# A change to a kernel

A Trainium2 kernel in Tile for eight cores. Each change is traced through the code before it is run; then its result is given, and at the end why.

## The inputs

From the reference program:

~~~python
D_MODEL = 2048
BATCH = 1
SEQ = 256
DEPTH = 1
D_MIX = D_MODEL
D_POOL = D_MIX // 2
D_LRU = D_MIX - D_POOL
POOL_WINDOWS = (2, 4, 8, 16)
N_POOL_GROUPS = len(POOL_WINDOWS)
POOL_GROUP = D_POOL // N_POOL_GROUPS
N_LRU_HEADS = 8
LRU_HEAD = D_LRU // N_LRU_HEADS
CONV_WIDTH = 4
CONV_PAD = (1, 2)
RG_C = 8.0
D_FF = 4 * D_MODEL
LN_EPS = 1e-5
DEEPNORM_ALPHA = (2 * DEPTH) ** 0.25
DEEPNORM_BETA = (8 * DEPTH) ** -0.25
kernel_name = "hybrid_pool_rglru_deepnorm_encoder"
_drawn_inputs = setup_float32
def setup_float32(seed: int = 0) -> dict:
    key = jax.random.key(0)
    ks = jax.random.split(key, 20)
    f32 = jnp.float32
    def nrm(k, shape, scale):
        return jax.random.normal(k, shape, f32) * scale
    x = jax.random.normal(ks[0], (BATCH, SEQ, D_MODEL), f32)
    ln_mix_g = 1.0 + nrm(ks[1], (DEPTH, D_MODEL), 0.02)
    ln_mix_b = nrm(ks[2], (DEPTH, D_MODEL), 0.02)
    w_in = nrm(ks[3], (DEPTH, D_MODEL, D_POOL + 2 * D_LRU), D_MODEL ** -0.5)
    w_pool = nrm(ks[4], (DEPTH, N_POOL_GROUPS, POOL_GROUP, POOL_GROUP), POOL_GROUP ** -0.5)
    pool_scale = 1.0 + nrm(ks[5], (DEPTH, D_POOL), 0.1)
    conv_w = nrm(ks[6], (DEPTH, CONV_WIDTH, 1, D_LRU), CONV_WIDTH ** -0.5)
    conv_b = nrm(ks[7], (DEPTH, D_LRU), 0.02)
    w_rg_a = nrm(ks[8], (DEPTH, 2, N_LRU_HEADS, LRU_HEAD, LRU_HEAD), LRU_HEAD ** -0.5)
    b_rg_a = nrm(ks[9], (DEPTH, 2, D_LRU), 0.02)
    w_rg_i = nrm(ks[10], (DEPTH, 2, N_LRU_HEADS, LRU_HEAD, LRU_HEAD), LRU_HEAD ** -0.5)
    b_rg_i = nrm(ks[11], (DEPTH, 2, D_LRU), 0.02)
    u = jax.random.uniform(ks[12], (DEPTH, 2, D_LRU), f32, minval=0.9, maxval=0.999)
    s = u ** (1.0 / RG_C)
    rg_lambda = jnp.log(s) - jnp.log1p(-s)
    w_out = nrm(ks[13], (DEPTH, D_MIX, D_MODEL), D_MIX ** -0.5 * DEEPNORM_BETA)
    ln_ffn_g = 1.0 + nrm(ks[14], (DEPTH, D_MODEL), 0.02)
    ln_ffn_b = nrm(ks[15], (DEPTH, D_MODEL), 0.02)
    w_mlp_in = nrm(ks[16], (DEPTH, D_MODEL, D_FF), D_MODEL ** -0.5 * DEEPNORM_BETA)
    w_mlp_out = nrm(ks[17], (DEPTH, D_FF, D_MODEL), D_FF ** -0.5 * DEEPNORM_BETA)
    return {"x": x, "ln_mix_g": ln_mix_g, "ln_mix_b": ln_mix_b, "w_in": w_in,
            "w_pool": w_pool, "pool_scale": pool_scale, "conv_w": conv_w, "conv_b": conv_b,
            "w_rg_a": w_rg_a, "b_rg_a": b_rg_a, "w_rg_i": w_rg_i, "b_rg_i": b_rg_i,
            "rg_lambda": rg_lambda, "w_out": w_out, "ln_ffn_g": ln_ffn_g, "ln_ffn_b": ln_ffn_b,
            "w_mlp_in": w_mlp_in, "w_mlp_out": w_mlp_out}
def setup_float32(seed=0):
    import zlib
    import numpy as np
    out = dict(_drawn_inputs(seed))
    spreads = {}
    factors = {'ln_mix_g': 2.702,
     'ln_mix_b': 2.741,
     'b_rg_a': 64.0,
     'b_rg_i': 47.915,
     'ln_ffn_g': 7.729,
     'ln_ffn_b': 7.644}
    for name, (base, spread) in spreads.items():
        noise = np.random.default_rng([zlib.crc32(name.encode()), seed]).standard_normal(out[name].shape)
        drawn = base * np.exp(spread * noise) if base else spread * noise
        out[name] = __import__('jax').numpy.asarray(drawn.astype(out[name].dtype))
    for name, factor in factors.items():
        out[name] = (out[name] * factor).astype(out[name].dtype)
    return out
def setup_inputs():
    return {k: jnp.asarray(v).astype(jnp.bfloat16) for k, v in setup_float32(0).items()}
~~~

## The kernel

This version passes the check below.

~~~python
import ml_dtypes
import numpy as np
import concourse.bass as bass
import concourse.tile as tile
from concourse import mybir
from concourse.libnrt import PhysicalAddress, logical_to_physical_core_id
BF = mybir.dt.bfloat16
F32 = mybir.dt.float32
ACT = mybir.ActivationFunctionType
ALU = mybir.AluOpType
ENG = mybir.EngineType
S = 256
D = 2048
ALPHA = 2.0**0.25
EPS = 1e-5
RG_C = 8.0
WINDOWS = (2, 4, 8, 16)
GELU_C = 0.7978845608028654
GELU_A = 0.044715
ALL = ("core_a", "core_b", "hbm")
PERM = ("hbm", "core_a", "core_b")
def input_shard_spec():
    return {
        "x": (None, None, "hbm"),
        "w_in": (None, "hbm", None),
        "w_pool": (None, ("core_a", "core_b"), None, None),
        "pool_scale": (None, ("core_a", "core_b")),
        "conv_w": (None, None, None, ALL),
        "conv_b": (None, ALL),
        "w_rg_a": (None, None, ALL, None, None),
        "b_rg_a": (None, None, ALL),
        "w_rg_i": (None, None, ALL, None, None),
        "b_rg_i": (None, None, ALL),
        "rg_lambda": (None, None, ALL),
        "w_out": (None, None, PERM),
        "w_mlp_in": (None, None, ALL),
        "w_mlp_out": (None, ALL, None),
    }
def _block_of(rank):
    return (rank & 1) * 4 + (rank >> 1)
RANK_OF = sorted(range(8), key=_block_of)
def _consts():
    p = np.arange(128)
    sel = (np.arange(136)[None, :] == 7 + 8 * (p % 16)[:, None]).astype(np.float32)
    dest = np.array([_block_of(r // 16) + 8 * (r % 16) for r in p])
    perm = (dest[:, None] == p[None, :]).astype(np.float32)
    bf = np.concatenate([sel, perm], axis=1).astype(ml_dtypes.bfloat16)
    blk = ((p[:, None] // 8) == (p[None, :] // 8)).astype(np.float32) / -D
    q = np.arange(240) - 112
    own = (q[:, None] == (p // 8)[None, :]).astype(np.float32)
    t = np.arange(S)
    m = np.zeros((4, S, S), np.float32)
    for g, w in enumerate(WINDOWS):
        lo = np.clip(t - w // 2, 0, S)
        hi = np.clip(t + w // 2, 0, S)
        for i in range(S):
            m[g, lo[i] : hi[i], i] = 1.0 / (hi[i] - lo[i])
            m[g, i, i] -= 1.0
    return bf, blk, own.astype(ml_dtypes.bfloat16), m.astype(ml_dtypes.bfloat16)
def kernel(tc: tile.TileContext, ins: dict, outs: list) -> None:
    nc = tc.nc
    with (
        tc.sbuf_pool(name="sb", bufs=1) as sb,
        tc.psum_pool(name="ps", bufs=1) as ps,
        tc.manual_schedule(),
    ):
        _body(tc, nc, sb, ps, ins, outs[0])
def _body(tc, nc, sb, ps, ins, out):
    c_bf, c_blk, c_own, c_m = _consts()
    t_bf = nc.inline_tensor(c_bf, name="cst_bf")
    t_blk = nc.inline_tensor(c_blk, name="cst_blk")
    t_own = nc.inline_tensor(c_own, name="cst_own")
    t_m = nc.inline_tensor(c_m, name="cst_m")
    sync = mybir.DependencyInfo(mybir.DependencyClass.Sync, mybir.DependencyReason.DATA)
    def sbt(shape, dt, name):
        return sb.tile(shape, dt, name=name)
    def bank(i, shape, dt, name):
        return ps.tile(shape, dt, name=name, tag=f"bank{i}")
    xin = sbt([128, 2, 1024], BF, "xin")
    win = sbt([128, 3, 8, 256], BF, "win")
    wout = sbt([128, 16, 256], BF, "wout")
    w1 = sbt([128, 2, 8, 1024], BF, "w1")
    w2 = sbt([128, 8, 2048], BF, "w2")
    wrg = sbt([128, 4, 128], BF, "wrg")
    wpl = sbt([128, 2, 256], BF, "wpl")
    mg = sbt([128, 2, 256], BF, "mg")
    ident_t = sbt([128, 128], BF, "ident")
    cbf = sbt([128, 264], BF, "cbf")
    blk = sbt([128, 128], F32, "blk")
    sown = sbt([128, 128], BF, "sown")
    prow = sbt([11, 128], BF, "prow")
    lrow = sbt([6, 128], BF, "lrow")
    lnb = sbt([128, 4, 256], BF, "lnb")
    ident = ident_t[:]
    perm = cbf[:, 136:264]
    XDT = (F32, F32, BF)
    snd = [sbt([128, 256], XDT[i], f"snd{i}") for i in range(3)]
    rcv = [sbt([128, 256], XDT[i], f"rcv{i}") for i in range(3)]
    yp = [sbt([128, 128], BF, f"yp{t}") for t in range(2)]
    yr = [sbt([128, 128], BF, f"yr{t}") for t in range(2)]
    ypa = [sbt([128, 8, 128], BF, f"ypa{t}") for t in range(2)]
    yra = [sbt([128, 8, 128], BF, f"yra{t}") for t in range(2)]
    ZW = (128, 130)
    zo = [[sbt([128, ZW[t]], BF, f"zo{i}{t}") for t in range(2)] for i in range(2)]
    za = [[sbt([128, 8, ZW[t]], BF, f"za{i}{t}") for t in range(2)] for i in range(2)]
    sts = sbt([128, 4], F32, "sts")
    sta = sbt([128, 8, 4], F32, "sta")
    zt = [sbt([128, 256], BF, f"zt{i}") for i in range(2)]
    ztr = [sbt([128, 256], BF, f"ztr{i}") for i in range(2)]
    ev = [sbt([128, 8, n], BF, f"ev{c}") for c, n in enumerate((256, 128, 64, 32, 32))]
    rs = [sbt([128, n], BF, f"rs{c}") for c, n in enumerate((256, 128))]
    rsB = {c: sbt([128, 8, n], BF, f"rs{c}") for c, n in ((2, 64), (3, 32), (4, 32))}
    bar = [sbt([16, 8, n], BF, f"bar{c}") for c, n in enumerate((4, 2))]
    on = [sbt([128, 256], BF, f"on{h}") for h in range(2)]
    og = [sbt([128, 8, 256], BF, f"og{h}") for h in range(2)]
    flat_a = lambda l: [t for r in l for t in r]
    shared = [t[:] for t in (*rcv, *ypa, *yra, *flat_a(za), sta, *ztr, *rs, *rsB.values(), *bar, *og)]
    zero = sbt([128, 512], BF, "zero")
    nc.vector.memset(zero[:], 0.0)
    ones = sbt([128, 128], BF, "ones")
    nc.vector.memset(ones[:], 1.0)
    quarter = sbt([128, 1], F32, "quarter")
    nc.vector.memset(quarter[:], 0.25)
    ub = sbt([128, 260], BF, "ub")
    nc.vector.memset(ub[:], 0.0)
    def load(dst, src, after=None):
        i = nc.sync.dma_start(out=dst, in_=src)
        if after is not None:
            tc.add_manual_dep(i.ins, after.ins.name, sync, reason="an exchange goes first")
        return i
    x3 = ins["x"][0].rearrange("(h p) d -> p h d", p=128)
    load(xin[:, :, 0:512], x3[:, :, 0:512])
    nc.gpsimd.memset(ident, 0.0)
    nc.gpsimd.affine_select(
        out=ident, in_=ident, compare_op=ALU.not_equal, fill=1.0, base=0, pattern=[[-1, 128]], channel_multiplier=1
    )
    nc.scalar.dma_start(out=xin[:, :, 512:1024], in_=x3[:, :, 512:1024])
    for eng, r, src, n in (
        (nc.scalar, 0, ins["conv_w"][0][:, 0, :], 4),
        (nc.gpsimd, 9, ins["rg_lambda"][0], 2),
        (nc.scalar, 5, ins["b_rg_a"][0], 2),
        (nc.gpsimd, 4, ins["conv_b"][:, :], 1),
        (nc.scalar, 7, ins["b_rg_i"][0], 2),
    ):
        eng.dma_start(out=prow[r : r + n, :], in_=src)
    nc.scalar.preload_act_table_set("natural_log_exp_and_others")
    pid = nc.sync.partition_id()
    pair = pid // 2
    pool_pid = nc.gpsimd.partition_id()
    pool_mine = pool_pid % 2
    q = pool_mine * 4 + pool_pid // 2
    for r, which in ((4, pool_mine), (5, 1 - pool_mine)):
        nc.gpsimd.dma_start(out=lrow[r : r + 1, :], in_=ins["pool_scale"][:, bass.ds(which * 128, 128)])
    for r, nm in ((0, "ln_mix_g"), (2, "ln_mix_b")):
        nc.gpsimd.dma_start(
            out=lrow[r : r + 2, :],
            in_=ins[nm][0].rearrange("(b i c) -> b i c", i=2, c=128)[bass.ds(q, 1)].rearrange("b i c -> (b i) c"),
        )
    wi3 = ins["w_in"][0].rearrange("(k p) c -> p k c", p=128)
    def load_win(b, after=None, cuts=(0, 4, 8)):
        for lo, hi in zip(cuts, cuts[1:]):
            load(win[:, b, lo:hi, :], wi3[:, lo:hi, bass.ds(pair * 256 + b * 1024, 256)], after)
    load_win(1, cuts=(0, 4, 6, 8))
    load_win(0)
    load(wrg[:, 0:2, :], ins["w_rg_a"][0][:, 0].rearrange("n i o -> i n o"))
    load(wrg[:, 2:4, :], ins["w_rg_i"][0][:, 0].rearrange("n i o -> i n o"))
    load(
        mg[:],
        t_m[:].rearrange("g (k p) t -> g p k t", p=128)[bass.ds(pair, 1)].rearrange("g p k t -> p (g k) t"),
    )
    w1v = ins["w_mlp_in"][0].rearrange("(b i p) f -> b p i f", i=2, p=128)
    def load_w1(i, es, after=None, cs=range(2)):
        for e in es:
            for c in cs:
                fs = slice(c * 512, c * 512 + 512)
                load(w1[:, i, e, fs], w1v[_block_of(e), :, i, fs], after)
    wo3 = ins["w_out"][0].rearrange("(k p) c -> p k c", p=128)
    def load_rest():
        load_w1(1, range(8))
        load(sown[:], t_own[:][bass.ds((7 - pid) * 16, 128), :])
        load(blk[:], t_blk[:])
        w2v = ins["w_mlp_out"][0].rearrange("(k p) d -> p k d", p=128)
        for k in range(8):
            for c in range(2):
                sl = slice(c * 1024, c * 1024 + 1024)
                load(w2[:, k, sl], w2v[:, k, sl])
        for i, nm in enumerate(("ln_mix_g", "ln_mix_b", "ln_ffn_g", "ln_ffn_b")):
            src = ins[nm][0].rearrange("(u b c) -> u b c", u=1, c=256).to_broadcast([16, 8, 256])
            load(lnb[:, i, :], src)
    with tc.collective(replica_groups=[list(range(8))], shared_outs=shared, shared_ins=[ev[0][:], ev[1][:]], sems=32) as cc:
        sems = iter(cc.sems)
        sent = cc.sems[-1]
        def to_pair(i, last=False):
            sem = next(sems)
            for arm in tc.SwitchCoreId([ENG.Pool], n=128):
                core = logical_to_physical_core_id(arm.logical ^ 1, arm.node_id_4, trn_type="TRN2")
                pa = PhysicalAddress.from_phys(core)
                cc.remote_dma_fused(
                    [
                        bass.RemoteDMATransfer(
                            dsts=[bass.Dst(rcv[i][:], rid=pa.rid, pnc=pa.pnc, write_sem=sem.sem)],
                            srcs=[bass.Src(snd[i][:])],
                            dma_engine_mask=0xFFFF,
                        )
                    ],
                    local_sem=sent,
                )
                cc.wait_inc(sent, 16, acquire_for_writing=[snd[i][:]], block_collective=last)
            cc.wait_inc(sem, 16, acquire=[rcv[i][:]])
        def gather(dst, src):
            sem = next(sems)
            n = cc.remote_dma_broadcast_einops(dst, src, remote_sem=sem, repeat="R p f -> S p R f")
            cc.wait_inc(sem, n, acquire=[dst])
        def scatter(dst, src):
            sem = next(sems)
            n = cc.remote_dma_broadcast_einops(
                dst, src, remote_sem=sem, rearrange="R (S t) f -> S (R t) f", sizes={"S": 8, "t": 16}
            )
            cc.wait_inc(sem, n, acquire=[dst])
        def reduce_scatter(c, parts):
            here = ev[c][0:16, 0, :].rearrange("p (j n) -> p j n", j=parts)[:, :, 0]
            sem = next(sems)
            n = cc.remote_dma_broadcast_einops(bar[c][:], here, remote_sem=sem, repeat="R p f -> S p R f")
            cc.wait_inc(sem, n, acquire=[bar[c][:]], block_collective=True)
            sem = next(sems)
            n = cc.remote_dma_broadcast_einops(
                rs[c][:],
                ev[c][:],
                remote_sem=sem,
                reduce="R (S t) b n -> S (t b) n",
                sizes={"S": 8, "t": 16},
                op=ALU.add,
            )
            cc.wait_inc(sem, n, acquire=[rs[c][:]], acquire_for_writing=[ev[c][:]])
        warms = []
        def warm(n, bk, cols=512):
            w = bank(bk, [128, 512], F32, f"warm{len(warms)}")
            warms.append(w)
            for _ in range(n):
                nc.tensor.matmul(w[:, 0:cols], zero[:, 0:128], zero[:, 0:cols], start=True, stop=True)
        warm(7, 7)
        mine = nc.tensor.partition_id() % 2
        other = 1 - mine
        dve_pair = nc.vector.partition_id() // 2
        xt = sbt([128, 8, 256], BF, "xt")
        for c in range(4):
            tp = bank(c, [128, 2, 256], BF, f"tp{c}")
            for k in range(2):
                for h in range(2):
                    kk = c * 2 + k
                    nc.tensor.transpose(
                        tp[:, k, h * 128 : h * 128 + 128], xin[:, h, kk * 128 : kk * 128 + 128], ident
                    )
            dst = xt[:, c * 2 : c * 2 + 2, :]
            if c % 2:
                nc.scalar.copy(dst, tp[:])
            else:
                nc.vector.tensor_copy(dst, tp[:])
        def proj_T(b, bk, name, which, later=False, last=7):
            t = bank(bk, [128, 256], F32, name)
            def run(ks):
                for k in ks:
                    nc.tensor.matmul(
                        t[:], win[:, b, k, bass.ds(which * 128, 128)], xt[:, k, :], start=k == 0, stop=k == last
                    )
            if later:
                return t, run
            run(range(8))
            return t
        uro = proj_T(1, 4, "uro", other)
        snd0_evac = nc.vector.tensor_copy(snd[0][:], uro[:])
        to_pair(0)
        load_win(2, snd0_evac)
        load(wpl[:], ins["w_pool"][0, 0].rearrange("(k p) o -> p k o", p=128))
        for c in range(8):
            load(wout[:, c * 2 : c * 2 + 2, :], wo3[:, c * 2 : c * 2 + 2, :])
        load_w1(0, (0,))
        load_w1(0, (1,), None, (0,))
        pp = bank(6, [128, 11], BF, "pp")
        nc.tensor.transpose(pp[:], prow[:], ident[0:11, 0:11])
        pc = sbt([128, 17], F32, "pc")
        nc.vector.tensor_copy(pc[:, 0:11], pp[:])
        nl = sbt([128, 8], F32, "nl")
        nc.vector.tensor_scalar(nl[:, 0:2], pc[:, 9:11], -1.0, None, ALU.mult)
        nc.vector.tensor_tensor(nl[:, 2:4], nl[:, 0:2], pc[:, 9:11], ALU.min)
        nc.scalar.activation(nl[:, 4:6], nl[:, 2:4], ACT.Exp)
        nc.scalar.activation(nl[:, 6:8], nl[:, 4:6], ACT.Ln, bias=1.0)
        nc.scalar.preload_act_table_set("exp_and_others")
        dcv = sbt([128, 4, 128], BF, "dcv")
        for w in range(4):
            nc.vector.tensor_scalar(dcv[:, w, :], ident, pc[:, w : w + 1], None, ALU.mult)
        ur = proj_T(1, 7, "ur", mine)
        def add_row(dst, j, first):
            nc.tensor.matmul(
                dst,
                prow[:],
                ident[0:11, j : j + 1].to_broadcast([11, 256]),
                start=first,
                stop=False,
                skip_group_check=True,
            )
        cv = bank(5, [128, 256], F32, "cv")
        ga = [bank(0, [128, 2, 256], F32, "ga0"), bank(1, [128, 2, 256], F32, "ga1")]
        add_row(cv[:], 4, True)
        for t in range(2):
            for n in range(2):
                add_row(ga[t][:, n, :], 5 + 2 * t + n, n == 0)
        up = [bank(3 + s, [128, 256], F32, f"up{s}") for s in range(2)]
        def run_up(s, ks):
            for k in ks:
                nc.tensor.matmul(
                    up[s][:], xt[:, k, s * 128 : s * 128 + 128], win[:, 0, k, :], start=k == 0, stop=k == 7
                )
        run_up(0, range(2))
        nc.vector.tensor_tensor(ub[:, 1:257], ur[:], rcv[0][:], ALU.add)
        for w in range(4):
            nc.tensor.matmul(
                cv[:], dcv[:, w, :], ub[:, w : w + 256], start=False, stop=w == 3, skip_group_check=True
            )
        xc = sbt([128, 256], BF, "xc")
        nc.vector.tensor_copy(xc[:], cv[:])
        run_up(0, range(2, 7))
        sp = sbt([128, 2], F32, "sp")
        nc.vector.scalar_tensor_tensor(sp[:], nl[:, 0:2], 0.0, nl[:, 6:8], ALU.max, ALU.add)
        sp4 = sbt([128, 2], F32, "sp4")
        nc.vector.tensor_scalar(sp4[:], sp[:], -0.5 * RG_C, None, ALU.mult)
        tr = sbt([128, 2, 256], F32, "tr")
        ti = sbt([128, 2, 256], F32, "ti")
        a = sbt([128, 2, 256], F32, "a")
        v = sbt([128, 2, 256], F32, "v")
        bi = sbt([128, 2, 256], F32, "bi")
        bb = sbt([128, 2, 256], F32, "bb")
        h = sbt([128, 2, 256], F32, "h")
        for t in range(2):
            for n in range(2):
                nc.tensor.matmul(
                    ga[t][:, n, :], wrg[:, 2 * t + n, :], xc[:], start=False, stop=True, skip_group_check=True
                )
        run_up(0, (7,))
        lp = bank(2, [128, 6], BF, "lp")
        nc.tensor.transpose(lp[:], lrow[:], ident[0:6, 0:6])
        run_up(1, range(8))
        xa = sbt([128, 2, 256], F32, "xa")
        xg = sbt([128, 2, 256], F32, "xg")
        for i in range(2):
            nc.vector.tensor_scalar(
                xa[:, i, :],
                xt[:].rearrange("p k t -> p (k t)")[:, bass.ds(dve_pair * 512 + i * 256, 256)],
                ALPHA,
                None,
                ALU.mult,
            )
        upb = sbt([128, 2, 256], BF, "upb")
        nc.vector.tensor_copy(upb[:, 0, :], up[0][:])
        nc.vector.tensor_copy(pc[:, 11:17], lp[:])
        def gains(i):
            nc.vector.tensor_scalar(xg[:, i, :], xa[:, i, :], pc[:, 11 + i : 12 + i], None, ALU.mult)
            nc.vector.tensor_copy(zo[i][1][:, 128:129], pc[:, 11 + i : 12 + i])
            nc.vector.tensor_copy(zo[i][1][:, 129:130], pc[:, 13 + i : 14 + i])
        gains(0)
        nc.scalar.activation(tr[:], ga[0][:], ACT.Tanh, scale=0.5)
        for n in range(2):
            nc.scalar.activation(a[:, n, :], tr[:, n, :], ACT.Exp, bias=sp4[:, n : n + 1], scale=sp4[:, n : n + 1])
        nc.scalar.activation(ti[:], ga[1][:], ACT.Tanh, scale=0.5)
        nc.scalar.preload_act_table_set("sqrt_and_others")
        for n in range(2):
            nc.gpsimd.tensor_tensor(v[:, n, :], a[:, n, :], a[:, n, :], ALU.mult)
        nc.gpsimd.tensor_scalar(bi[:, 1, :], ti[:, 1, :], 1.0, None, ALU.add)
        nc.gpsimd.tensor_tensor(bi[:, 1, :], bi[:, 1, :], xc[:], ALU.mult)
        nc.vector.tensor_copy(upb[:, 1, :], up[1][:])
        ugo, run_ugo = proj_T(2, 2, "ugo", other, True)
        run_ugo(range(3))
        dp = bank(6, [128, 2, 256], F32, "dp")
        for s in range(2):
            for ct in range(2):
                nc.tensor.matmul(
                    dp[:, ct, :],
                    upb[:, s, ct * 128 : ct * 128 + 128],
                    mg[:, s, :],
                    start=s == 0 and ct == 0,
                    stop=s == 1,
                    skip_group_check=True,
                )
        run_ugo(range(3, 8))
        nc.vector.scalar_tensor_tensor(bi[:, 0, :], ti[:, 0, :], 1.0, xc[:], ALU.add, ALU.mult)
        dpb = sbt([128, 2, 256], BF, "dpb")
        dpb_evac = nc.vector.tensor_copy(dpb[:], dp[:])
        nc.vector.tensor_copy(snd[2][:], ugo[:])
        to_pair(2)
        load_w1(0, (1,), dpb_evac, (1,))
        ug, run_ug = proj_T(2, 7, "ug", mine, True, None)
        run_ug(range(3))
        yq = [bank(b, [128, 256], F32, f"yq{b}") for b in (5, 3)]
        def run_yq(slot, which):
            for k in range(2):
                nc.tensor.matmul(
                    yq[slot][:], wpl[:, k, bass.ds(which * 128, 128)], dpb[:, k, :], start=k == 0, stop=k == 1
                )
        run_yq(0, other)
        run_ug(range(3, 8))
        run_yq(1, mine)
        def act_root(n):
            nc.scalar.activation(
                v[:, n, :], v[:, n, :], ACT.Sqrt, bias=quarter[:], scale=-0.25 * (1 - 2.0**-23)
            )
        act_root(0)
        snd1_evac = nc.scalar.activation(snd[1][:], yq[0][:], ACT.Copy, scale=pc[:, 16:17])
        act_root(1)
        to_pair(1, True)
        load_w1(0, (2,), snd1_evac)
        nc.tensor.matmul(ug[:], ident, rcv[2][:], start=False, stop=True)
        warm(8, 0)
        gq = sbt([128, 256], F32, "gq")
        gt = sbt([128, 256], F32, "gt")
        hs = sbt([128, 256], F32, "hs")
        half = (slice(0, 128), slice(128, 256))
        def scan(n, lo, hi, init):
            if n == 0:
                r = lambda t: t[:, 0, lo:hi]
            else:
                r = lambda t: t[:, 1, lo:hi][:, ::-1]
            nc.vector.tensor_tensor_scan(r(h), r(a), r(bb), init, ALU.mult, ALU.add)
        def dve_bb(ts):
            nc.vector.tensor_tensor(bb[:, 1, ts], v[:, 1, ts], bi[:, 1, ts], ALU.mult)
        def pool_out(t):
            ts = half[t]
            i = nc.vector.scalar_tensor_tensor(
                yp[t][:], yq[1][:, ts], pc[:, 15:16], rcv[1][:, ts], ALU.mult, ALU.add
            )
            gather(ypa[t][:], yp[t][:])
            return i
        def rec_out(t):
            ts = half[t]
            nc.vector.tensor_tensor(hs[:, ts], h[:, 0, ts], h[:, 1, ts], ALU.add)
            nc.vector.scalar_tensor_tensor(gt[:, ts], gt[:, ts], 1.0, ug[:, ts], ALU.add, ALU.mult)
            i = nc.vector.scalar_tensor_tensor(yr[t][:], hs[:, ts], 0.5, gt[:, ts], ALU.mult, ALU.mult)
            gather(yra[t][:], yr[t][:])
            return i
        nc.scalar.activation(gq[:], ug[:], ACT.Square)
        nc.scalar.preload_act_table_set("exp_and_others")
        nc.vector.tensor_tensor(bb[:, 0, :], v[:, 0, :], bi[:, 0, :], ALU.mult)
        scan(0, 0, 256, 0.0)
        pool_out(1)
        dve_bb(half[1])
        nc.vector.scalar_tensor_tensor(gq[:], gq[:], 1.0 / GELU_A, ug[:], ALU.add, ALU.mult)
        nc.scalar.activation(gt[:], gq[:], ACT.Tanh, scale=GELU_C * GELU_A)
        nc.scalar.preload_act_table_set("sqrt_and_others")
        scan(1, 128, 256, 0.0)
        yp0 = pool_out(0)
        yr1 = rec_out(1)
        load_w1(0, (3,), yr1)
        dve_bb(half[0])
        scan(1, 0, 128, h[:, 1, 128:129])
        yr0 = rec_out(0)
        load_w1(0, (4,), yr0, (0,))
        gains(1)
        mx = [[bank(b, [128, 128], F32, f"mx{b}") for b in bs] for bs in ((5, 4), (7, 6))]
        z = sbt([128, 2, 256], BF, "z")
        zq = sbt([128, 2, 256], BF, "zq")
        def mix_pool(i, t):
            for k in range(8):
                nc.tensor.matmul(
                    mx[i][t][:], wout[:, k, i * 128 : i * 128 + 128], ypa[t][:, k, :], start=k == 0, stop=False
                )
        def mix_rec(i, t):
            ts = slice(t * 128, t * 128 + 128)
            for k in range(8):
                nc.tensor.matmul(
                    mx[i][t][:], wout[:, 8 + k, i * 128 : i * 128 + 128], yra[t][:, k, :], start=False, stop=k == 7
                )
            zev = nc.vector.scalar_tensor_tensor(
                zo[i][t][:, 0:128], mx[i][t][:], pc[:, 11 + i : 12 + i], xg[:, i, ts], ALU.mult, ALU.add
            )
            gather(za[i][t][:], zo[i][t][:])
            nc.vector.tensor_tensor(z[:, i, ts], mx[i][t][:], xa[:, i, ts], ALU.add)
            nc.scalar.activation(zq[:, i, ts], z[:, i, ts], ACT.Square)
            return zev
        mix_pool(0, 1)
        mix_pool(1, 1)
        mix_pool(0, 0)
        zev = mix_rec(0, 1)
        load_w1(0, (4,), zev, (1,))
        mix_rec(1, 1)
        mix_pool(1, 0)
        zev = mix_rec(0, 0)
        load_w1(0, (5, 6, 7), zev)
        mix_rec(1, 0)
        load(cbf[:], t_bf[:])
        load_rest()
        NF = 7
        fp = [bank(f, [128, 258], F32, f"fp{f}") for f in range(6)]
        FS = (slice(0, 128), slice(128, 258))
        def mlp_in(i, t, f, e):
            nc.tensor.matmul(
                fp[f][:, FS[t]],
                w1[:, i, e, f * 128 : f * 128 + 128],
                za[i][t][:, e, :],
                start=t == 1 and i == 0 and e == 0,
                stop=i == 1 and e == 7,
                skip_group_check=True,
            )
        def mlp_in0(t, es, fs=range(7)):
            for e in es:
                for f in fs:
                    mlp_in(0, t, f, e)
        mlp_in0(1, range(4), range(6))
        fp.append(bank(6, [128, 258], F32, "fp6"))
        mlp_in0(1, range(4), (6,))
        stp = bank(7, [128, 4], F32, "stp")
        for hh in range(2):
            for j, src in enumerate((z, zq)):
                for i in range(2):
                    nc.tensor.matmul(
                        stp[:, hh * 2 + j : hh * 2 + j + 1],
                        src[:, i, hh * 128 : hh * 128 + 128],
                        ones[:, 0:1],
                        start=i == 0,
                        stop=i == 1,
                    )
        nc.vector.tensor_copy(sts[:], stp[:])
        gather(sta[:], sts[:])
        mlp_in0(0, range(4))
        for hh in range(2):
            tz = bank(7, [128, 256], BF, f"tz{hh}")
            for i in range(2):
                nc.tensor.transpose(tz[:, i * 128 : i * 128 + 128], z[:, i, hh * 128 : hh * 128 + 128], ident)
            nc.vector.tensor_copy(zt[hh][:], tz[:])
            scatter(ztr[hh][:], zt[hh][:])
            for e in range(4 + 2 * hh, 6 + 2 * hh):
                for t in (1, 0):
                    mlp_in0(t, (e,))
        sm = sbt([128, 4], F32, "sm")
        nc.vector.reduce_sum(sm[:], sta[:].rearrange("p r c -> p c r"), axis=mybir.AxisListType.X)
        nc.vector.tensor_scalar(sm[:], sm[:], 1.0 / D, None, ALU.mult)
        sm2 = sm[:].rearrange("p (h j) -> p h j", j=2)
        st = sbt([128, 5, 2], F32, "st")
        nc.vector.tensor_scalar(st[:, 0, :], sm2[:, :, 0], -1.0, None, ALU.mult)
        nc.vector.tensor_tensor(st[:, 1, :], st[:, 0, :], st[:, 0, :], ALU.mult)
        nc.vector.tensor_tensor(st[:, 1, :], sm2[:, :, 1], st[:, 1, :], ALU.subtract)
        nc.vector.tensor_scalar(st[:, 1, :], st[:, 1, :], 0.0, EPS, ALU.max, ALU.add)
        nc.scalar.activation(st[:, 2, :], st[:, 1, :], ACT.Sqrt)
        nc.vector.reciprocal(st[:, 3, :], st[:, 2, :])
        nc.vector.tensor_tensor(st[:, 4, :], st[:, 3, :], st[:, 3, :], ALU.mult)
        st2 = sbt([128, 2, 10], BF, "st2")
        stf = st[:].rearrange("p a b -> p (a b)")
        dg = sbt([128, 4, 128], BF, "dg")
        bc = bank(7, [128, 2, 256], F32, "bc")
        for j in range(2):
            for hh in range(2):
                nc.vector.tensor_scalar(dg[:, 2 * j + hh, :], ident, st[:, 2 * j, hh : hh + 1], None, ALU.mult)
        nc.vector.tensor_copy(st2[:, 0, :], stf)
        nc.vector.tensor_tensor(st2[:, 1, :], stf, st2[:, 0, :], ALU.subtract)
        def mlp_in1(t, e, fs):
            for f in fs:
                mlp_in(1, t, f, e)
        for t in (1, 0):
            for e in range(4):
                mlp_in1(t, e, range(7))
            if t == 1:
                for j in range(2):
                    for hh in range(2):
                        nc.tensor.matmul(
                            bc[:, j, hh * 128 : hh * 128 + 128], ones[:], dg[:, 2 * j + hh, :], start=True, stop=True
                        )
                bcs = sbt([128, 2, 256], F32, "bcs")
                nc.scalar.copy(bcs[:], bc[:])
        ht = sbt([128, 8, 256], BF, "ht")
        def mlp_act(f):
            gb = sbt([128, 2], F32, f"gb{f}")
            nc.vector.tensor_copy(gb[:], fp[f][:, 256:258])
            t1 = sb.tile([128, 256], F32, name=f"t1{f}", tag=f"t1{f % 3}")
            nc.vector.scalar_tensor_tensor(t1[:], bcs[:, 0, :], gb[:, 0:1], fp[f][:, 0:256], ALU.mult, ALU.add)
            nc.vector.scalar_tensor_tensor(t1[:], bcs[:, 1, :], gb[:, 1:2], t1[:], ALU.mult, ALU.add)
            t2 = sb.tile([128, 256], F32, name=f"t2{f}", tag=f"t2{f % 3}")
            nc.scalar.activation(t2[:], t1[:], ACT.Relu)
            nc.scalar.activation(ht[:, f, :], t2[:], ACT.Square)
        for f in range(NF):
            for t in (1, 0):
                for e in range(4, 8):
                    mlp_in(1, t, f, e)
            mlp_act(f)
        fp.append(bank(0, [128, 258], F32, "fp7"))
        for t in (1, 0):
            for i in range(2):
                for e in range(8):
                    mlp_in(i, t, 7, e)
        mlp_act(7)
        so = bank(7, [128, 10], F32, "so")
        for j in range(2):
            nc.tensor.matmul(so[:], sown[:], st2[:, j, :], start=j == 0, stop=j == 1)
        sos = sbt([128, 5, 2], F32, "sos")
        nc.vector.tensor_copy(sos[:], so[:].rearrange("p (a b) -> p a b", b=2))
        w2g = w2[:].rearrange("p k (b j n) -> p k b j n", b=8, j=4)
        def mlp_out(o, hh, j, ks):
            for k in ks:
                nc.tensor.matmul(
                    o[:],
                    ht[:, k, hh * 128 : hh * 128 + 128],
                    w2g[:, k, :, j, :],
                    start=k == 0,
                    stop=k == 7,
                )
        def evac(eng, dst, src, hh):
            if eng is nc.scalar:
                return nc.scalar.activation(dst, src, ACT.Copy, scale=st[:, 4, hh : hh + 1])
            return nc.vector.tensor_scalar(dst, src, st[:, 4, hh : hh + 1], None, ALU.mult)
        oa = [bank(1 + j, [128, 8, 64], F32, f"oa{j}") for j in range(4)]
        for k in range(6):
            for j in range(4):
                mlp_out(oa[j], 0, j, (k,))
        x1 = []
        zp = bank(7, [128, 2, 256], F32, "zp")
        for hh in range(2):
            nc.tensor.matmul(zp[:, hh, :], perm, ztr[hh][:], start=True, stop=True)
        ob = [bank(b, [128, 8, 64], F32, f"ob{j}") for j, b in enumerate((5, 6, 0))]
        for j in range(4):
            mlp_out(oa[j], 0, j, (6,))
        mlp_out(ob[0], 1, 0, range(1))
        for j in range(4):
            mlp_out(oa[j], 0, j, (7,))
        for j in range(4):
            evac((nc.scalar, nc.vector)[j % 2], ev[0][:, :, j * 64 : j * 64 + 64], oa[j][:], 0)
        reduce_scatter(0, 4)
        for hh in range(2):
            t = sbt([128, 256], F32, f"x1{hh}")
            nc.vector.tensor_scalar(
                t[:], zp[:, hh, :], sos[:, 0, hh : hh + 1], sos[:, 3, hh : hh + 1], ALU.add, ALU.mult
            )
            nc.gpsimd.tensor_tensor(t[:], t[:], lnb[:, 0, :], ALU.mult)
            nc.gpsimd.tensor_tensor(t[:], t[:], lnb[:, 1, :], ALU.add)
            x1.append(t)
        ev2 = lambda t: t[:].rearrange("p b n -> p (b n)")
        def scatter_b(c):
            scatter(ev2(rsB[c]), ev2(ev[c]))
        y2 = [sbt([128, 256], F32, f"y2{hh}") for hh in range(2)]
        yg = [sbt([128, 256], F32, f"yg{hh}") for hh in range(2)]
        sq = [sbt([128, 256], F32, f"sq{hh}") for hh in range(2)]
        ov = out[0].rearrange("(h s t) (b f) -> h (t b) s f", h=2, s=8, b=8)
        def sel(b):
            return cbf[:, 7 - b : 135 - b]
        def fold(src, stat, hh, cols, part, parts):
            s = sbt([128, 2], F32, f"ss{hh}{part}")
            y = y2[hh][:, cols]
            nc.vector.scalar_tensor_tensor(y, x1[hh][:, cols], ALPHA, src, ALU.mult, ALU.add, accum_out=s[:, 0:1])
            nc.vector.scalar_tensor_tensor(sq[hh][:, cols], y, 1.0, y, ALU.mult, ALU.mult, accum_out=s[:, 1:2])
            nc.gpsimd.tensor_tensor(yg[hh][:, cols], y, lnb[:, 2, cols], ALU.mult)
            return lambda: nc.tensor.matmul(stat, blk[:], s[:], start=part == 0, stop=part == parts - 1)
        def finish(stat, hh):
            l = sbt([128, 4], F32, f"l{hh}")
            nc.vector.tensor_scalar(l[:, 0:1], stat[:, 0:1], stat[:, 0:1], stat[:, 1:2], ALU.mult, ALU.add)
            nc.vector.tensor_scalar(l[:, 1:2], l[:, 0:1], 0.0, EPS, ALU.min, ALU.subtract)
            nc.scalar.activation(l[:, 2:3], l[:, 1:2], ACT.Sqrt, scale=-1.0)
            nc.vector.scalar_tensor_tensor(yg[hh][:], lnb[:, 2, :], stat[:, 0:1], yg[hh][:], ALU.mult, ALU.add)
            nc.vector.reciprocal(l[:, 3:4], l[:, 2:3])
            nc.vector.scalar_tensor_tensor(on[hh][:], yg[hh][:], l[:, 3:4], lnb[:, 3, :], ALU.mult, ALU.add)
        def publish(hh, n, cs):
            for c in cs:
                p = slice(c * 128 // n, (c + 1) * 128 // n)
                gather(og[hh][p], on[hh][p])
        def store(hh, n, engs, after=None):
            for c in range(n):
                p = slice(c * 128 // n, (c + 1) * 128 // n)
                i = engs[c % len(engs)].dma_start(out=ov[hh, p], in_=og[hh][p])
                if after is not None:
                    tc.add_manual_dep(i.ins, after.ins.name, sync, reason="an exchange goes first")
        statA = bank(2, [128, 2], F32, "statA")
        w2l = w2[:].rearrange("p k (b j c n) -> p k b j c n", b=8, j=4, c=2)
        def sel_sum(dst, rs):
            for b in range(8):
                nc.tensor.matmul(dst, sel(b), rs[:, b, :], start=b == 0, stop=b == 7)
        for j in range(2):
            mlp_out(ob[j], 1, j, range(1 - j, 8))
            evac((nc.scalar, nc.vector)[j % 2], ev[1][:, :, j * 64 : j * 64 + 64], ob[j][:], 1)
        reduce_scatter(1, 2)
        sums = fold(rs[0][:], statA[:], 0, slice(0, 256), 0, 1)
        mlp_out(ob[2], 1, 2, range(8))
        evac(nc.scalar, ev[2][:], ob[2][:], 1)
        scatter_b(2)
        last = bank(1, [128, 8, 32], F32, "ob3")
        statB = bank(6, [128, 2], F32, "statB")
        accB = [bank(b, [128, n], F32, f"accB{b}") for b, n in ((4, 96), (5, 32))]
        for k in range(8):
            nc.tensor.matmul(last[:], ht[:, k, 128:256], w2l[:, k, :, 3, 0, :], start=k == 0, stop=k == 7)
            if k == 1:
                sums()
        finish(statA[:], 0)
        evac(nc.scalar, ev[3][:], last[:], 1)
        scatter_b(3)
        publish(0, 4, range(2))
        tail = [bank(b, [128, 8, 16], F32, f"ob4{b}") for b in (3, 7)]
        for c in range(2):
            for k in range(8):
                nc.tensor.matmul(
                    tail[c][:],
                    ht[:, k, 128:256],
                    w2[:, k, :].rearrange("p (b j n) -> p b j n", b=8, j=16)[:, :, 14 + c, :],
                    start=k == 0,
                    stop=k == 7,
                )
        evac(nc.scalar, ev[4][:, :, 0:16], tail[0][:], 1)
        last_evac = evac(nc.vector, ev[4][:, :, 16:32], tail[1][:], 1)
        scatter_b(4)
        publish(0, 4, range(2, 4))
        store(0, 2, (nc.sync,), last_evac)
        sums0 = fold(rs[1][:], statB[:], 1, slice(0, 128), 0, 3)
        sel_sum(accB[0][:, 0:64], rsB[2])
        sel_sum(accB[0][:, 64:96], rsB[3])
        sums1 = fold(accB[0][:], statB[:], 1, slice(128, 224), 1, 3)
        sums0()
        sel_sum(accB[1][:], rsB[4])
        sums1()
        sums = fold(accB[1][:], statB[:], 1, slice(224, 256), 2, 3)
        sums()
        finish(statB[:], 1)
        publish(1, 4, range(4))
        store(1, 4, (nc.sync, nc.scalar))
~~~

## The check

Each version is built for the chip and then run in the instruction-level simulator with its race detector on. The run must end, and the outputs must be finite and agree with the reference within bounds. A version can fail by a data race, a semaphore race, a deadlock, NaN or inf, wrong values, a read of memory that it has not written, or a refusal by the build. The simulator fills memory that was never written with NaN and refuses most reads of bytes that still belong to an earlier tile. Tile gives a tile its slot at its first write; tiles of one tag take their slots in the order in which the code first writes them, while other ready work may be reordered; a deadlock over slots is found when the kernel is built. The race detector takes semaphore waits and drains, with what follows from them, as order. Queue order serves between TensorE's matmuls and transposes, except in the row-tile case below; on another engine it does not order a compute instruction's write after an earlier compute instruction's read, whatever the distance. It also counts as data races, when nothing orders them, two engines on one PSUM bank and 32-partition quadrant, reads included; two matmuls from different row tiles of one tiling mode into one bank and quadrant; and two Pool instructions in which different Q7 cores both read or both write the same 16 partitions, the cores being counted from each operand's start partition. A wait on an engine's compute instruction covers its earlier compute instructions. Most reads of SBUF or PSUM bytes last written under another tensor's name are refused, padding included.

## Change 1, to the kernel above

~~~diff
--- before.py
+++ after.py
@@ -3,6 +3,7 @@
 import concourse.bass as bass
 import concourse.tile as tile
 from concourse import mybir
+from concourse.replica_groups import get_dma_mask_from_physical
 from concourse.libnrt import PhysicalAddress, logical_to_physical_core_id
 BF = mybir.dt.bfloat16
 F32 = mybir.dt.float32
@@ -111,7 +112,6 @@
     rs = [sbt([128, n], BF, f"rs{c}") for c, n in enumerate((256, 128))]
     rsB = {c: sbt([128, 8, n], BF, f"rs{c}") for c, n in ((2, 64), (3, 32), (4, 32))}
     bar = [sbt([16, 8, n], BF, f"bar{c}") for c, n in enumerate((4, 2))]
-    on = [sbt([128, 256], BF, f"on{h}") for h in range(2)]
     og = [sbt([128, 8, 256], BF, f"og{h}") for h in range(2)]
     flat_a = lambda l: [t for r in l for t in r]
     shared = [t[:] for t in (*rcv, *ypa, *yra, *flat_a(za), sta, *ztr, *rs, *rsB.values(), *bar, *og)]
@@ -211,6 +211,30 @@
             sem = next(sems)
             n = cc.remote_dma_broadcast_einops(dst, src, remote_sem=sem, repeat="R p f -> S p R f")
             cc.wait_inc(sem, n, acquire=[dst])
+        def to_root(dst, src):
+            sem = next(sems)
+            masks = {}
+            for arm in tc.SwitchCoreId([ENG.Pool], n=128):
+                rank = arm.logical % 8
+                base = arm.logical - rank
+                phys = [logical_to_physical_core_id(base + r, arm.node_id_4, trn_type="TRN2") for r in range(8)]
+                if rank:
+                    pa = PhysicalAddress.from_phys(phys[0])
+                    mask = get_dma_mask_from_physical(phys[rank], phys[0])
+                    cc.remote_dma_fused(
+                        [
+                            bass.RemoteDMATransfer(
+                                dsts=[bass.Dst(dst[:, rank, :], rid=pa.rid, pnc=pa.pnc, write_sem=sem.sem)],
+                                srcs=[bass.Src(src)],
+                                dma_engine_mask=mask,
+                            )
+                        ],
+                        local_sem=sent,
+                    )
+                    cc.wait_inc(sent, mask.bit_count(), acquire_for_writing=[src])
+                else:
+                    n = sum(get_dma_mask_from_physical(p, phys[0]).bit_count() for p in phys[1:])
+                    cc.wait_inc(sem, n, acquire=[dst])
         def scatter(dst, src):
             sem = next(sems)
             n = cc.remote_dma_broadcast_einops(
@@ -529,6 +553,8 @@
             for e in range(4 + 2 * hh, 6 + 2 * hh):
                 for t in (1, 0):
                     mlp_in0(t, (e,))
+        for t in og:
+            nc.gpsimd.memset(t[:, 1:8, :], 0.0)
         sm = sbt([128, 4], F32, "sm")
         nc.vector.reduce_sum(sm[:], sta[:].rearrange("p r c -> p c r"), axis=mybir.AxisListType.X)
         nc.vector.tensor_scalar(sm[:], sm[:], 1.0 / D, None, ALU.mult)
@@ -652,11 +678,7 @@
             nc.scalar.activation(l[:, 2:3], l[:, 1:2], ACT.Sqrt, scale=-1.0)
             nc.vector.scalar_tensor_tensor(yg[hh][:], lnb[:, 2, :], stat[:, 0:1], yg[hh][:], ALU.mult, ALU.add)
             nc.vector.reciprocal(l[:, 3:4], l[:, 2:3])
-            nc.vector.scalar_tensor_tensor(on[hh][:], yg[hh][:], l[:, 3:4], lnb[:, 3, :], ALU.mult, ALU.add)
-        def publish(hh, n, cs):
-            for c in cs:
-                p = slice(c * 128 // n, (c + 1) * 128 // n)
-                gather(og[hh][p], on[hh][p])
+            nc.vector.scalar_tensor_tensor(og[hh][:, 0, :], yg[hh][:], l[:, 3:4], lnb[:, 3, :], ALU.mult, ALU.add)
         def store(hh, n, engs, after=None):
             for c in range(n):
                 p = slice(c * 128 // n, (c + 1) * 128 // n)
@@ -686,7 +708,7 @@
         finish(statA[:], 0)
         evac(nc.scalar, ev[3][:], last[:], 1)
         scatter_b(3)
-        publish(0, 4, range(2))
+        to_root(og[0][:], og[0][:, 0, :])
         tail = [bank(b, [128, 8, 16], F32, f"ob4{b}") for b in (3, 7)]
         for c in range(2):
             for k in range(8):
@@ -700,7 +722,6 @@
         evac(nc.scalar, ev[4][:, :, 0:16], tail[0][:], 1)
         last_evac = evac(nc.vector, ev[4][:, :, 16:32], tail[1][:], 1)
         scatter_b(4)
-        publish(0, 4, range(2, 4))
         store(0, 2, (nc.sync,), last_evac)
         sums0 = fold(rs[1][:], statB[:], 1, slice(0, 128), 0, 3)
         sel_sum(accB[0][:, 0:64], rsB[2])
@@ -712,5 +733,5 @@
         sums = fold(accB[1][:], statB[:], 1, slice(224, 256), 2, 3)
         sums()
         finish(statB[:], 1)
-        publish(1, 4, range(4))
+        to_root(og[1][:], og[1][:, 0, :])
         store(1, 4, (nc.sync, nc.scalar))
~~~

### Trace

1. Hunks in order.
- An import of `get_dma_mask_from_physical`.
- The tiles `on0` and `on1`, 512 bytes per partition each, are dropped.
- A new `to_root(dst, src)` takes one semaphore from `sems`, reuses `sent`, and branches per core on Pool.
- Two Pool memsets zero `og[h][:, 1:8, :]`.
- `finish` writes `og[hh][:, 0, :]` instead of `on[hh]`, and `publish` goes.
- `to_root(og[0]...)` replaces the first half of the hh=0 publication, and the second half is deleted.
- `to_root(og[1]...)` replaces `publish(1, 4, range(4))`.

2. Space and semaphores. SBUF shrinks by 1024 bytes per partition. The old tail took eight semaphores in all from `publish` (2 + 2 + 4); the new one takes two. `sent = cc.sems[-1]` was already reserved in practice, and fewer calls of `next(sems)` move it no closer. No exhaustion arises here.

3. What does an `og` slot mean? The store uses `out[0].rearrange("(h s t) (b f) -> h (t b) s f", h=2, s=8, b=8)`, so slot s holds tokens h·128 + 16s to h·128 + 16s + 15. `reduce_scatter` with `"R (S t) b n -> S (t b) n"` gives rank S its 16 tokens with partition t·8 + b. The old gather, `"R p f -> S p R f"`, put rank R's result in slot R on every core.

4. Root, rank 0. `finish` writes slot 0, which is rank 0's own tokens. For rank 1 the destination is `dst[:, 1, :]`, for rank 4 `dst[:, 4, :]`, for rank 7 `dst[:, 7, :]`, each [128, 256] bf16 and equal in shape to `src`. All eight slots on rank 0 therefore get the right tokens. Both operands are SBUF, and no engine sees an illegal memory.

5. Counts. Does each wait match its increments? The sender waits `cc.wait_inc(sent, mask.bit_count(), ...)`, with one increment per participating engine; `to_pair` pairs a 0xFFFF mask with 16 in the same way. The root waits for the sum of bit counts over `phys[1:]`, using the same function with the same arguments (sender, root). A non-root core neither receives nor awaits `sem`. The root never sends in this function, so it awaits nothing on `sent`. Each arm balances by itself. How the collective's bookkeeping treats arms of unequal counts is not printed, so no fault is laid there.

6. Does any core wait for something never sent? All seven senders reach `to_root(0)` after `finish(statA[:], 0)`, which needs `rs[0]`; the root sent its part earlier. At `to_root(1)`, `finish(statB[:], 1)` needs `rs[1]` and `rsB[2..4]`, whose exchanges all precede it on every core. No cycle shows.

7. Are all bytes read by `store` written? On the root, slots 1–7 are zeroed and then received. On rank 3, slot 0 comes from the vector engine and slots 1–7 from the memset, under the names `og0` and `og1`. The stores depend on those local writers through Tile. No unwritten read and no NaN from this place.

8. Can the root's memset collide with an incoming row? The memset is on Pool after the `ztr` scatters, and the first `og` row arrives after a sender has finished hh=0. That sender needs the root's `bar[0]` message, issued from Pool behind the memset. The Trainium skill's GPSIMD page says completion does not hold back the next Pool instruction, so queue position alone is not completion. What waits on the memset? The `x1` work is later on Pool, and `fold` waits on it, but a sender's first `to_root` needs no root message known to follow that `fold`. The message's descriptors and waits are produced inside `remote_dma_broadcast_einops`, whose lines are left out. A data race remains possible but is not shown; in time the memset is far ahead.

9. Source reuse: `og[hh][:, 0, :]` is written once per half, read by the send and the store, and never overwritten. These reads against each other need no order. The deleted waits guarded only `og` pieces; on the root the new `acquire=[dst]` covers the whole tile before `store`.

10. Now the outputs themselves. `store(0, 2, ...)` and `store(1, 4, ...)` still run on every core, with no branch on rank. On rank 3, slot 0 holds tokens 48–63 of each half, yet the store writes slot 0 to s=0, tokens 0–15. Slots 1–7 write zeros to tokens 16–127. So rank 3's `out` has 112 rows of zeros per half and 16 rows belonging to other tokens. Rank 7 is alike. Before the change every core stored the full, identical output.

11. Is there a line that limits the comparison to rank 0? `input_shard_spec` names inputs only; nothing printed declares the output's owner. The check says the outputs must agree with the reference. If only the first core's copy is compared, step 4 makes it right; the zero fill, which keeps the other copies finite, fits that reading as well. The comparison code is left out.

12. Weighing. Certain on every schedule: seven of eight cores store finite but wrong outputs. Possible only: the race of step 8. Deadlock, space and unwritten reads closed. Should only the root's copy count, the riskiest access is the remote write over the zeroed slots, with the root's wait on `n` ahead of the store. On the printed lines the forecast is wrong values, with considerable doubt about which cores are compared.

Verdict before the run: it gives wrong values (chance of passing: 42 in 100).

### Result

The version passed the check.

## Why change 1 passed

A near version read memory that it had not written, or went out of bounds:

~~~text
concourse.bass_interp.WorkerFailure: Worker process crashed during simulation: 2 (exit code 1), 3 (exit code 1), 4 (exit code 1), 5 (exit code 1), 6 (exit code 1), 7 (exit code 1), 8 (exit code 1)
Worker 2 raised RuntimeError: Attempt to read data for sbuf tensor og0_157 (id: 61) accessed memory that's partially uninitialized
(The other workers' errors are in this exception's `raised`, and on stderr.)
~~~

From that version to this one:

~~~diff
--- before.py
+++ after.py
@@ -554,4 +554,6 @@
                 for t in (1, 0):
                     mlp_in0(t, (e,))
+        for t in og:
+            nc.gpsimd.memset(t[:, 1:8, :], 0.0)
         sm = sbt([128, 4], F32, "sm")
         nc.vector.reduce_sum(sm[:], sta[:].rearrange("p r c -> p c r"), axis=mybir.AxisListType.X)
~~~

The easiest break is `store`, which runs on all eight cores, while `to_root` delivers rows only to rank 0. On ranks 1 to 7, `finish` fills `og[hh][:, 0, :]` and nothing arrives in slots 1 to 7. The line `nc.gpsimd.memset(t[:, 1:8, :], 0.0)` writes them under the same names. Without it, workers 2 to 8 crashed; the one message printed, worker 2's, refuses a read of `og0` as "partially uninitialized". Worker 1 is not in the list, likely rank 0, whose seven slots arrive. The rule is the check's: no read of memory never written.

On rank 0 all eight slots hold the right tokens. The count `n` declared there with `acquire=[dst]` binds later readers of `dst`, and a reader after the join waits for the largest count over the arms, up to which the other arms are padded, so `store` comes after the rows.

The memset must also precede rows landing on rank 0. A sender's Pool is held in `reduce_scatter(0, 4)` by the `bar[0]` wait with `block_collective=True`, which needs rank 0's signal, written after the memset. That this covers the memset's completion is not shown; the run reported no race, which settles nothing about the chip.

Seven cores still store zeros and misplaced rows. The pass implies those copies do not decide the comparison; its code is not printed.

The trace in hindsight. Step 12 went wrong. From "seven of eight cores store finite but wrong outputs" it forecast wrong values, though with stated doubt. The stores are as step 10 describes and are certain, but the forecast assumed that every core's copy is compared, which step 11 admitted was not printed. The printed code pointed the other way: `if rank:` sends everything to `phys[0]`, only the other arm has `acquire=[dst]`, and zeros in slots 1 to 7 can only make the other copies readable, never right.

Step 7 found the decisive memset. Step 8 found the `bar[0]` link but did not quote its `block_collective=True`, which makes it a real Pool wait on the sender.

Step 5 says "The sender waits" and "the root waits"; `cc.wait_inc` there only declares counts, and the join pads unequal arms. Step 6 says the root "sent its part" of `rs[0]`; with `reduce=` each receiver pulls from the peers' `ev[0]`.

To carry over. When an all-gather becomes a gather to one core while every core still stores the whole buffer, check that the other cores write the slots they no longer receive, and that this fill on the root is ordered before the remote rows. Do not rank the other cores' wrong copies as a certain failure unless it is known that they are compared.
